# A change to a kernel

A Trainium2 kernel in raw Bass. Each change is traced through the code before it is run; then its result is given, and at the end why.

## The inputs

From the reference program:

~~~python
D_MODEL = 1024
BATCH = 1
SEQ = 256
DEPTH = 1
RET_HEADS = 4
RET_DK = 256
RET_DV = 512
RET_CHUNK = 128
RET_QK_W = RET_HEADS * RET_DK
RET_V_W = RET_HEADS * RET_DV
ATT_GROUPS = ((128, 1), (512, 4), (2048, 16))
N_ATT_GROUPS = len(ATT_GROUPS)
ATT_HEADS_PER_GROUP = 4
ATT_HEAD_DIM = 128
ATT_GROUP_W = ATT_HEADS_PER_GROUP * ATT_HEAD_DIM
N_ATT_HEADS = N_ATT_GROUPS * ATT_HEADS_PER_GROUP
REL_BUCKETS = 32
REL_MAX_DIST = 2048
D_FF = 4 * D_MODEL
N_BRANCHES = 2
RMS_EPS = 1e-6
GN_EPS = 1e-5
ROPE_BASE = 10000.0
IN_SIZES = ([RET_QK_W, RET_QK_W, RET_V_W, RET_V_W]
            + [ATT_GROUP_W] * (3 * N_ATT_GROUPS)
            + [D_MODEL] * N_BRANCHES)
IN_COLS = sum(IN_SIZES)
IN_OFFSETS = [sum(IN_SIZES[:i + 1]) for i in range(len(IN_SIZES) - 1)]
DEPTH_2 = 2
MLA_HEADS = 8
MLA_NOPE = 64
MLA_ROPE = 32
MLA_V = 64
MLA_Q_RANK = 256
MLA_KV_RANK = 128
Q_BLOCK = 128
POS_MAX_OFFSET = 4096
MLSTM_HEADS = 4
MLSTM_DH = 64
MLSTM_CHUNK = 64
M_INIT = -1e30
TOP_K = 2
def setup_inputs(seed=0):
    out = dict(first_inputs(seed))
    for name, value in second_inputs(seed + 1).items():
        if name != "x":
            out[name + "_2"] = value
    return out
def setup_inputs(seed=0):
    import zlib
    import numpy as np
    out = dict(_drawn_inputs(seed))
    spreads = {}
    factors = {'norm1_g': 3.435,
     'ret_gn_g': 5.767,
     'ret_gn_b': 5.675,
     'norm2_g': 2.747,
     'mla_q_norm_2': 8.0,
     'mla_kv_norm_2': 8.0,
     'mlstm_norm_2': 8.0,
     'ssd_conv_b_2': 8.0,
     'ssd_d_2': 8.0,
     'ssd_norm_2': 6.902,
     'router_group_b_2': 8.0,
     'router_expert_b_2': 7.161}
    for name, (base, spread) in spreads.items():
        noise = np.random.default_rng([zlib.crc32(name.encode()), seed]).standard_normal(out[name].shape)
        drawn = base * np.exp(spread * noise) if base else spread * noise
        out[name] = __import__('jax').numpy.asarray(drawn.astype(out[name].dtype))
    for name, factor in factors.items():
        out[name] = (out[name] * factor).astype(out[name].dtype)
    return out
~~~

## The kernel

This version passes the check below. Parts that the changes do not touch are left out, as marked.

~~~python
from contextlib import ExitStack
import concourse.bass as bass
import numpy as np
from concourse import mybir
F32 = mybir.dt.float32
F32R = mybir.dt.float32r
I32 = mybir.dt.int32
ALU = mybir.AluOpType
ACT = mybir.ActivationFunctionType
AX = mybir.AxisListType
P = 128
S = 256
TOK = S // P
D = 1024
KC = D // P
NT = 512
RH, RDK, RDV = 4, 256, 512
GROUPS = ((128, 1), (512, 4), (2048, 16))
AH, ADH = 4, 128
N_AH = len(GROUPS) * AH
BUCKETS, MAX_DIST = 32, 2048
# ... lines 22 to 33 left out
ROW_B, ROW_LO = 32, 64
NEG = -1e30
UNIT = 1024
SLOTS = 4
RAW = 8
PIECE = 2
UP = 4
# ... lines 41 to 43 left out
U_RET_IN = 0
# ... lines 45 to 49 left out
U_WO = U_ATT_OUT + 4
U_MLP = U_WO + 8
U_LAYERS = U_MLP + FF_TILES * 8
# ... lines 53 to 62 stand in the diff
def hidden_hi(e, q):
    return 4 * (e - 1) + 2 * q + 2
# ... lines 65 to 71 left out
PRE = 3
# ... lines 73 to 94 left out
T_H1 = 0
T_RET = T_H1 + 4
T_ATT = T_RET + 4 * RH
T_MERGE = T_ATT + 4
T_H2 = T_MERGE + 8
# ... lines 100 to 118 left out
HALVES = 2
# ... lines 120 to 139 left out
def head_at(p, after):
    q = p - after
# ... lines 142 to 148 stand in the diff
    return sum(k < n for k in DVE_LO)
def raw_slot(k):
    return k % (RAW - PIECE) if k < U_MIX else k % RAW
def raw_round(k):
    return k // (RAW - PIECE) + 1 if k < U_MIX else k // RAW + N_ADA - 1
def program(nc, A):
    ctx = ExitStack()
    with ctx:
# ... lines 157 to 160 left out
        def sem(name):
            return ctx.enter_context(nc.semaphore(name))
        w_raw = sb("w_raw", [P, RAW, UNIT])
        w_hi = sb("w_hi", [P, SLOTS, UNIT], F32R)
        w_lo = sb("w_lo", [P, SLOTS, UNIT], F32R)
        xT = sb("xT", [P, KC, 2, S], F32R)
        xT_hi, xT_lo = xT[:, :, 0, :], xT[:, :, 1, :]
# ... lines 168 to 170 left out
        x_sb = sb("x_sb", [P, TOK, D])
        mod = sb("mod", [P, 6 * D])
        ident = sb("ident", [P, P])
        with nc.sbuf_tensor("arena", [P, 20480], F32) as arena:
            pass
        arena_r = sb("arena_r", [P, 20480], F32R)
        scr = sb("scr", [P, 2, 384])
        sm = sb("sm", [P, 896])
        pos_i = sb("pos_i", [P, TOK], I32)
        og_i = sb("og_i", [P, EGROUPS + 1], I32)
        G = pb("G", [P, 2, NT])
# ... lines 182 to 195 stand in the diff
        lo_ready = sem("lo_ready")
        lo_dve = sem("lo_dve")
# ... lines 198 to 203 left out
        unit_used = sem("unit_used")
        t_ready = sem("t_ready")
        t_hi = sem("t_hi")
# ... lines 207 to 209 left out
        mod_sum = sem("mod_sum")
        mod_out = sem("mod_out")
# ... lines 212 to 214 left out
        bias_row = sem("bias_row")
        bias_rows_out = sem("bias_rows_out")
        sumsq_ready = sem("sumsq_ready")
        bias_stored = sem("bias_stored")
        h_ready = sem("h_ready")
# ... lines 220 to 273 left out
        t_lo = sem("t_lo")
        acc_ready = sem("acc_ready")
        ffn_h = sem("ffn_h")
        tab_split = sem("tab_split")
# ... lines 278 to 284 stand in the diff
        rs_ready = sem("rs_ready")
        acc_free = sem("acc_free")
# ... lines 287 to 333 left out
        qkT = arena[:, 12288:16384].rearrange("p (c s) -> p c s", s=S)
        W = arena[:, 16384:18432]
# ... lines 336 to 349 stand in the diff
        var = [sm[:, 16 + t:17 + t] for t in range(TOK)]
        ccol, csil = sm[:, 0:8], sm[:, 8:16]
# ... lines 352 to 453 left out
            return AC[:, 2 * tile_i + b, :].rearrange("p (c n) -> p c n", n=P)
        def spans(d):
# ... lines 456 to 463 stand in the diff
            def piece(at, s):
                src = A["w_stream"][at] if isinstance(at, int) else A["w_stream"][bass.ds(at, 1), :, :].rearrange("o p n -> p (o n)")
                sp.dma_start(w_raw[:, s * PIECE:(s + 1) * PIECE, :].rearrange("p u n -> p (u n)"), src).then_inc(raw_landed[s], 16)
            def lows_done(n):
                if n <= U_JOINED:
                    sp.wait_ge(lo_ready, n - of_dve(n))
                    if of_dve(n):
                        sp.wait_ge(lo_dve, of_dve(n))
                else:
# ... lines 473 to 504 stand in the diff
            sp.dma_start(inv_row, A["inv_freq"].partition_broadcast(P)).then_inc(pos_loaded, 16)
            sp.dma_start(pos_i[:, :], A["pos_col"]).then_inc(pos_loaded, 16)
            for r in range(1, U_MIX // (RAW - PIECE)):
                for s in range(2 if r == 1 else 0, n_ring):
                    if s == n_ring - 1:
                        sp.wait_ge(ada_used, ADA_FIRST + PIECE * r)
# ... lines 511 to 513 left out
                if r == 2:
                    sp.dma_start(arena[:, 18432:19968], A["const1"][:, 0:1536]).then_inc(decay_loaded, 16)
            for s in range(n_ring):
                if s == n_ring - 1:
                    sp.wait_ge(ada_used, ADA_FIRST + (N_ADA - 2) * KC)
                else:
                    sp.wait_ge(lo_ready, U_MIX - (RAW - PIECE) + PIECE * (s + 1))
# ... lines 521 to 525 left out
            def expert_piece(at, s):
                src = A["w_expert"][bass.ds(at, 1), :, :].rearrange("o p n -> p (o n)")
                sp.dma_start(w_raw[:, s * PIECE:(s + 1) * PIECE, :].rearrange("p u n -> p (u n)"), src).then_inc(raw_landed[s], 16)
            for l in range(LAYERS):
# ... lines 530 to 536 left out
                def first_units(at):
                    for u, done_sem in enumerate((unit_landed, raw_landed[0])):
                        src = A["w_expert"][bass.ds(at, 1), :, u * UNIT:(u + 1) * UNIT].rearrange("o p n -> p (o n)")
                        sp.dma_start(w_raw[:, u, :], src).then_inc(done_sem, 16)
# ... lines 541 to 556 left out
            for t in range(TOK):
                for b in range(HALVES):
                    cols = slice(b * NT, (b + 1) * NT)
                    sp.wait_ge(x_ready, HALVES * (LAYERS * TOK + t) + b + 1)
                    sp.dma_start(A["out"][0, t * P:(t + 1) * P, cols], x_sb[:, t, cols]).then_inc(out_stored, 16)
            sp.wait_ge(out_stored, 16 * TOK * HALVES)
        @block.gpsimd
        def _(pool):
            pool.memset(mod[:, 2 * D:], 0.0).then_inc(mod_cleared_b, 1)
            def lo(n, k, width):
                raw = raw_slot(n + k) if isinstance(n, int) else k % RAW
                pool.wait_ge(hi_ready, n + (k + 1))
                for a in range(0, UNIT, width):
                    cols = slice(a, a + width)
# ... lines 571 to 576 left out
            pool.wait_ge(bias_in_loaded, 32)
# ... lines 578 to 587 stand in the diff
                lo_round(i * RAW, UNIT // 2)
# ... lines 589 to 616 left out
        def _(act):
# ... lines 618 to 629 left out
            def his(a, b, n=0):
                for k in range(a, b):
                    hi(n, k)
# ... lines 633 to 652 left out
            def square(at, t, c):
                act.wait_ge(res_ready, at + HALVES * t + c + 1)
                act.activation(h_sb[:, t, c * NT:(c + 1) * NT], x_sb[:, t, c * NT:(c + 1) * NT], ACT.Square,
                               accum_out=ssq[:, HALVES * t + c:HALVES * t + c + 1]).then_inc(sumsq_ready, 1)
            def turn_hi_x(n, t, amid=None):
                for b in range(2):
                    if b == 1 and amid:
                        amid()
                    act.wait_ge(t_ready, n + b + 1)
                    act.activation(xT_hi[:, 4 * b:4 * b + 4, t * P:(t + 1) * P],
                                   T[:, b, :].rearrange("p (c n) -> p c n", n=P), ACT.Copy).then_inc(t_hi, 1)
            def activate(n_done):
                act.wait_ge(unit_used, n_done)
                act.activation(tile(0), G[:, :, :], ACT.Relu).then_inc(act_out, 1)
            def hidden_half(e, q):
                act.wait_ge(unit_used, done(U_MLP + UP + 8 * (e - 1) + 2 * (q + 1)))
                act.activation(hid_half[q], hid_banks(q)[:, :, S:], ACT.Copy).then_inc(hidden_act, 1)
            def hidden_round(e, q):
# ... lines 671 to 677 stand in the diff
            act.dma_start(tab[0:BUCKETS, :], A["rel_bias"]).then_inc(bias_in_loaded, 16)
            act.wait_ge(mod_cleared_b, 1)
# ... lines 680 to 712 stand in the diff
                def turned(q, tk):
                    act.wait_ge(rqk_ready, 2 * q + tk + 1)
# ... lines 715 to 727 stand in the diff
                    turned(q, tk)
                if 6 <= j < 6 + RH:
                    h = j - 6
                    act.wait_ge(ro_ready, h + 1)
                    act.activation(tile(h), AC[:, 2:4, :], ACT.Copy).then_inc(ro_out, 1)
                    his(U_RET_IN + UP * (j + 2), U_RET_IN + UP * (j + 2) + 1)
                    root(R_GN + h, sm[:, 32 + 2 * h:34 + 2 * h])
                if 8 <= j < N_RET_IN:
# ... lines 736 to 742 stand in the diff
                    return
                flat = A["rel_scratch"].rearrange("h p n -> h (p n)")[g * AH:(g + 1) * AH, :]
                for t, (c0, n) in enumerate(((0, P), (P, S))):
                    a = S - 1 - t * P
                    src = flat[:, a:a + P * (2 * S - 1)].rearrange("h (p n) -> p h n", n=2 * S - 1)[:, :, 0:n]
                    act.dma_start(rel[g][:, :, c0:c0 + n], src).then_inc(rel_loaded[g], 16)
            down_his(0, U_RET_OUT, T_RET, 2 * RH, load_bias)
            his(U_ATT_IN + SLOTS, POS0 - UP + SLOTS)
            for p in range(-UP, N_POS):
# ... lines 752 to 754 left out
                if k is not None:
# ... lines 756 to 758 left out
                    act.activation(a_e[:, k % 2, 0:P], scr[:, k % 2, 0:P], ACT.Exp, bias=anm[:, 2 * k:2 * k + 1],
                                   accum_out=aden[:, 2 * k:2 * k + 1])
                    act.activation(a_e[:, k % 2, P:384], scr[:, k % 2, P:384], ACT.Exp, bias=anm[:, 2 * k + 1:2 * k + 2],
                                   accum_out=aden[:, 2 * k + 1:2 * k + 2]).then_inc(ae_ready, 1)
# ... lines 763 to 1069 left out
        def _(pe):
            def mm3(out, xh, xl, wh, wl, start, stop):
                pe.matmul(out, xh, wh, start=start, stop=False)
                pe.matmul(out, xh, wl, start=False, stop=False)
                return pe.matmul(out, xl, wh, start=False, stop=stop)
            def low_half(n, k):
                if not isinstance(n, int) or n + k >= U_JOINED:
                    pe.wait_ge(lo_ready, n + (k + 1))
                elif k in DVE_LO:
                    pe.wait_ge(lo_dve, of_dve(k + 1))
                else:
                    pe.wait_ge(lo_ready, k + 1 - of_dve(k))
# ... lines 1082 to 1130 left out
            def up_normed(n, k, banks, tn, src, ready, at, turned=None, busy=(0, 0), late=0, width=NT):
                def half(t, u):
                    if u % (UP // HALVES) == 0:
                        pe.wait_ge(t_lo, tn + 2 * t + u // (UP // HALVES) + 1)
                turn_x(tn, 0, src, ready, at, busy)
                if turned:
                    turned()
                for u in range(UP):
                    if u == UP - 1:
                        turn_x(tn + 2, 1, src, ready, at + HALVES)
                        keep_busy(AC[:, 0, :], late)
                    half(0, u)
                    up_tile(n, k, u, 0, banks, None, width)
                for u in range(UP):
                    half(1, u)
                    up_tile(n, k, u, 1, banks, None, width)
# ... lines 1147 to 1193 left out
            def down_pairs(n, k, t, src, pairs, before=None, tail=True, tail4=None):
                for q in range(pairs + 1):
# ... lines 1196 to 1205 left out
                    if q >= 1:
                        pe.wait_ge(t_lo, t + 2 * q)
# ... lines 1208 to 1211 left out
            def hidden_up(e):
                for u in range(UP):
# ... lines 1214 to 1217 left out
                    elif u == 2:
                        pe.wait_ge(t_lo, T_MLP + TOK)
                    pe.wait_ge(lo_ready, k + 1)
                    bank, s = hid_banks(q)[:, b, :], k % SLOTS
                    for c in range(KC):
                        w = slice(c * P, (c + 1) * P)
                        pe.matmul(bank.rearrange("p (x n) -> p x n", x=2), w_hi[:, s, w], xT[:, c, :, :], start=c == 0, stop=False)
# ... lines 1225 to 1261 stand in the diff
                    pe.wait_ge(rope_done, j + 1)
                    if n >= 2:
# ... lines 1264 to 1276 left out
            def ret_out(h):
                b, v = h % 2, tile(4 + h)
                pe.wait_ge(rs_out, h + 1)
                if h >= 1:
                    pe.wait_ge(ro_out, h)
# ... lines 1282 to 1313 stand in the diff
                        pe.wait_ge(g_free, G_CREDIT + (j - 1 if j != 4 else 2))
                    else:
                        pe.wait_ge(rg_gated, j - 9)
                    up(0, U_RET_IN + j * UP, (G, AC)[j % 2])
# ... lines 1318 to 1377 left out
            pe.wait_ge(ao_out, N_AH)
# ... lines 1379 to 1385 left out
                pe.wait_ge(merged_ready, q // 2 + 1)
            down_pairs(0, U_ATT_OUT, T_ATT, lambda q: tile(0)[:, :, q * 256:(q + 1) * 256], 2, att_head)
# ... lines 1388 to 1394 stand in the diff
            hidden_up(1)
            down(0, U_MLP + 2 * UP, 4, True, False)
            for e in range(1, FF_TILES):
                k, y_hi, y_lo = U_MLP + 8 + 8 * e, hid_hi[e % 2], hid_lo[e % 2]
# ... lines 1399 to 1801 left out
        def _(dve):
# ... lines 1803 to 1812 left out
            def lo_x_half(n, t, b):
                dve.wait_ge(t_hi, n + b + 1)
                chunks, s = slice(4 * b, 4 * b + 4), slice(t * P, (t + 1) * P)
# ... lines 1816 to 1831 left out
            def half(c):
                return slice(c * NT, (c + 1) * NT)
# ... lines 1834 to 1840 left out
            def rms_var(at, t):
# ... lines 1842 to 1844 left out
                dve.tensor_scalar(var[t], var[t], 1.0 / D, 1e-6, ALU.mult, ALU.add).then_inc(var_ready, 1)
# ... lines 1846 to 1851 left out
            def read_tile(dst, banks, n_done):
                dve.wait_ge(unit_used, n_done)
# ... lines 1854 to 1858 left out
            def scaled(t, c, A1, dst):
                dve.scalar_tensor_tensor(dst, x_sb[:, t, half(c)], var[t], A1[:, half(c)], ALU.mult, ALU.mult)
            def shifted(t, c, sh, src):
                dve.tensor_tensor(h_sb[:, t, half(c)], src, mod[:, sh * D + c * NT:sh * D + (c + 1) * NT], ALU.add).then_inc(h_ready, 1)
            def dve_lo(i):
# ... lines 1864 to 1879 stand in the diff
                for s in range(s0, s1):
                    q = (i * KC + s) // PIECE - 2 * (RAW // PIECE)
                    raw = RAW - PIECE + s % PIECE
                    dve.wait_ge(raw_landed[raw // PIECE], 16 * (q + 2))
                    dve.scalar_tensor_tensor(m, w_raw[:, raw, :], csil[:, s:s + 1], m, ALU.mult, ALU.add).then_inc(ada_used, 1)
                    dep()
                if s1 == KC:
                    dve.memset(sm[:, 892:893], 0.0).then_inc(ada_summed, 1)
            dve.memset(mod[:, 0:2 * D], 0.0).then_inc(mod_cleared_a, 1)
            dve.memset(sm[:, 892:893], 0.0).then_inc(unit_used, SLOTS)
# ... lines 1890 to 1899 left out
            dve.tensor_copy(tab_hi, tab)
            dep()
# ... lines 1902 to 1932 stand in the diff
                dve.wait_ge(unit_used, done(ret_tile_end(j)))
# ... lines 1934 to 1954 left out
            def group_norm(h):
                o, cols = tile(h), slice(h * RDV, (h + 1) * RDV)
# ... lines 1957 to 1991 left out
            dve.wait_ge(decay_loaded, 16)
# ... lines 1993 to 1999 stand in the diff
            ret_in_tile(7)
# ... lines 2001 to 2014 left out
            dve.wait_ge(unit_used, done(U_JOINED))
            dve.memset(sm[:, 893:894], 0.0).then_inc(lo_ready, len(DVE_LO))
# ... lines 2017 to 2085 left out
            def acc_wait(n, n_done, t, c):
                if (t, c) != (TOK - 1, HALVES - 1):
                    dve.wait_ge(acc_ready, n + HALVES * t + c + 1)
                else:
                    dve.wait_ge(unit_used, n_done)
# ... lines 2091 to 2102 left out
            def gated_residual(g, t, c):
                tmp = AC_tok[:, t, half(c)]
# ... lines 2105 to 2111 stand in the diff
                gated_residual(g, t, c)
            def scaled_and_shifted(t):
                for c in range(HALVES):
                    scaled(t, c, norm2_row, AC_tok[:, t, half(c)])
# ... lines 2116 to 2668 left out
def weight_stream(a):
# ... lines 2670 to 2680 left out
    for l in range(LAYERS):
# ... lines 2682 to 2696 left out
        we = a["router_expert_w_2"][l].transpose(1, 0, 2).reshape(D, EXPERTS)
        router = np.concatenate([a["router_group_w_2"][l], we], axis=1)
        affine = np.concatenate([a[k][l].reshape(KC, P).T for k in ("ln1_g_2", "ln1_b_2")], axis=1)
        router = np.concatenate([router.reshape(KC, P, -1).transpose(1, 0, 2).reshape(P, -1), affine], axis=1)
# ... lines 2701 to 2708 stand in the diff
    units = np.concatenate([ada[:first], mixed.reshape(-1, PIECE, P, UNIT), units[n_first:]], axis=0)
    return by_piece(units)
def by_piece(units):
    return np.ascontiguousarray(units.reshape(-1, PIECE, P, UNIT).transpose(0, 2, 1, 3)).reshape(-1, P, PIECE * UNIT)
# ... lines 2713 to 2715 left out
        both = np.concatenate([a["expert_w_gate_2"][l], a["expert_w_up_2"][l]], axis=2)
        for w, down in zip(both, a["expert_w_down_2"][l]):
            parts += [up_units(w), down_units(down)]
    return by_piece(np.concatenate(parts, axis=0))
def bucket_of(dist):
    exact = BUCKETS // 2
    d = np.maximum(dist, 1).astype(np.float32)
    scale = np.float32(np.log(MAX_DIST / exact))
    large = exact + (np.log(d / np.float32(exact)) / scale * np.float32(BUCKETS - exact)).astype(np.int32)
    return np.where(dist < exact, dist, np.minimum(large, BUCKETS - 1))
def shape_constants():
# ... lines 2727 to 2732 left out
    half = RDK // 2
# ... lines 2734 to 2759 left out
def kernel(**inputs):
# ... lines 2761 to 2763 left out
    arrays = shape_constants()
    arrays["w_stream"] = weight_stream(a)
    arrays["w_expert"] = expert_pieces(a)
    arrays["slot_iota"] = np.arange(1, S + 1, dtype=np.float32)
# ... lines 2768 to 2776 stand in the diff
                            ("ln1_g_2", "ln1_b_2", "ln2_g_2", "ln2_b_2", "mla_q_norm_2", "mla_kv_norm_2", "mlstm_gate_bias_2",
                             "ssd_dt_bias_2", "ssd_a_log_2", "ssd_d_2", "ssd_norm_2", "mlstm_norm_2", "router_group_b_2",
                             "router_expert_b_2")]) for l in range(LAYERS)]
    arrays["rows2"] = np.stack(rows + rows[-1:])
# ... lines 2781 to 2783 left out
    arrays = {n: np.ascontiguousarray(v) for n, v in arrays.items()}
    nc = bacc.Bacc("TRN2", target_bir_lowering=False, num_devices=1)
    A = {n: nc.dram_tensor(n, v.shape, mybir.dt.from_np(v.dtype), kind="ExternalInput").ap() for n, v in arrays.items()}
    A["rel_scratch"] = nc.dram_tensor("rel_scratch", (N_AH, P + 1, NT), F32, kind="Internal").ap()
    A["out"] = nc.dram_tensor("out", a["x"].shape, F32, kind="ExternalOutput").ap()
# ... lines 2789 to 2791 left out
~~~

## The check

Each version is built for the chip and then run in the instruction-level simulator with its race detector on. The run must end, and the outputs must be finite and agree with the reference within bounds. A version can fail by a data race, a semaphore race, a deadlock, NaN or inf, wrong values, a read of memory that it has not written, or a refusal by the build. The simulator fills memory that was never written with NaN and refuses most reads of bytes that still belong to an earlier tile.

## Change 1, to the kernel above

~~~diff
--- before.py
+++ after.py
@@ -53,10 +53,12 @@
 ADA_ORDER = (1, 0, 2, 3, 4, 5)
 N_ADA = len(ADA_ORDER)
 U_MIX = 16 * 6
-ADA_DVE = (range(0, KC), range(3, KC))
-ADA_PE = range(0, 3)
-ADA_FIRST = sum(len(r) for r in ADA_DVE)
-DVE_LO = [U_RET_IN, U_RET_IN + 2 * SLOTS] + [U_RET_IN + UP * j - 1 for j in (11, 12, 13)]
+QUARTERS = 4
+QC = KC // QUARTERS
+QW = 2 * QC * P
+ADA_FIRST = QUARTERS * KC
+N_SUMMED = QUARTERS - 2
+DVE_LO = [U_RET_IN, U_RET_IN + 10] + [U_RET_IN + UP * j - 1 for j in (11, 12, 13)]
 U_JOINED = U_ATT_FIRST + UP
 def half_out(e, q):
     return 4 * (e - 1) + 2 * q + 1
@@ -142,7 +144,7 @@
     g, h = q // PER_GROUP, q % PER_GROUP // 2
     return g * AH + h if q >= 0 and q % 2 == 0 and g < len(GROUPS) and h < AH else None
 def first_unit(j, u):
-    return U_RET_IN + 2 * PRE * (u // 2) + 2 * j + u % 2
+    return U_RET_IN + PRE * u + j
 def ret_tile_end(j):
     return first_unit(j, UP - 1) + 1 if j < PRE else U_RET_IN + (j + 1) * UP
 def of_dve(n):
@@ -182,14 +184,14 @@
         AC = pb("AC", [P, 4, NT])
         T = pb("T", [P, 2, NT])
         AC_tok = AC[:, :, :].rearrange("p (t c) n -> p t (c n)", t=TOK)
-        half_landed = [sem("half_landed%d" % q) for q in range(KC // PIECE)]
+        quarter_landed = [sem("quarter_landed%d" % q) for q in range(2 * 2)]
         raw_landed = [sem("raw_landed%d" % s) for s in range(RAW // PIECE)]
         c_loaded = sem("c_loaded")
         mod_cleared_a = sem("mod_cleared_a")
         ada_b_loaded = sem("ada_b_loaded")
         ada_used = sem("ada_used")
         x_loaded = sem("x_loaded")
-        norm1_loaded = sem("norm1_loaded")
+        rstd_done = sem("rstd_done")
         ident_loaded = sem("ident_loaded")
         cst_loaded = sem("cst_loaded")
         pos_loaded = sem("pos_loaded")
@@ -278,7 +280,7 @@
         onehot_round = sem("onehot_round")
         decay_loaded = sem("decay_loaded")
         scale_sum = sem("scale_sum")
-        scale_out = sem("scale_out")
+        h_turned = sem("h_turned")
         ada_summed = sem("ada_summed")
         rope_done = sem("rope_done")
         rs_out = sem("rs_out")
@@ -336,14 +338,18 @@
         decay = arena[:, 18432:19968].rearrange("p (h n) -> p h n", h=RH)
         cosR = arena[:, 19968:20224].rearrange("p (t n) -> p t n", t=TOK)
         sinR = arena[:, 20224:20480].rearrange("p (t n) -> p t n", t=TOK)
-        half_home = [arena[:, a:a + UNIT] for a in (0, 1024, 12288, 13312, 14336, 15360, 2048, 5120)]
-        mod1 = mod[:, 0:2 * D].rearrange("p (c v n) -> p c v n", c=HALVES, v=2)
+        quarter_home = [w_raw[:, a:a + PIECE, :].rearrange("p u n -> p (u n)") for a in (4, 6)]
+        quarter_home += [arena[:, a:a + PIECE * UNIT] for a in (12288, 14336, 7680, 9728, 1536, 3584)]
+        mod1 = mod[:, 0:QUARTERS * QW].rearrange("p (q n) -> p q n", q=QUARTERS)
+        xs = W.rearrange("p (t n) -> p t n", t=TOK)
+        h_full = arena[:, 11776:12288]
+        a_col, s_col, g_col = [sm[:, a:a + KC] for a in (336, 344, 352)]
         onehot = arena[0:BUCKETS + 1, 0:1536].rearrange("p (g n) -> p g n", g=len(GROUPS))
-        onehot_r = arena_r[0:BUCKETS + 1, 13312:14848].rearrange("p (g n) -> p g n", g=len(GROUPS))
-        tab_hi, tab_lo = [arena_r[0:BUCKETS + 1, a:a + N_AH] for a in (14848, 14848 + N_AH)]
+        onehot_r = arena_r[0:BUCKETS + 1, 18432:19968].rearrange("p (g n) -> p g n", g=len(GROUPS))
+        tab_hi, tab_lo = [arena_r[0:BUCKETS + 1, a:a + N_AH] for a in (5632, 5632 + N_AH)]
         tab = sm[0:BUCKETS + 1, 480:480 + N_AH]
-        row_banks = [T[:, 0, :], T[:, 1, :]] + [AC[:, b, :] for b in range(2)]
-        bias_vec = arena[:, 6144:12288].rearrange("p (h n) -> p h n", h=N_AH)
+        row_banks = [AC[0:AH, 1 + g, :] for g in range(len(GROUPS))]
+        bias_vec = arena[0:AH, 6144:7680].rearrange("p (g n) -> p g n", g=len(GROUPS))
         h_sb = arena[:, 3072:5120].rearrange("p (t n) -> p t n", t=TOK)
         ones_col = sm[:, 894:895]
         norm2_row = arena[:, 12288:13312]
@@ -456,8 +462,10 @@
             return ((0, 0, S), (1, P, S)) if d == 0 else ((0, 0, P), (1, 0, S))
         def done(n):
             return n + SLOTS
-        def turn_bank(c, t):
-            return (AC[:, 2 + t, :], T[:, t, :])[c]
+        def turn_bank(q):
+            return T[:, q % 2, :]
+        def sum_cols(q):
+            return T[:, (q + 1) % 2, 0:2 * QC]
         turned_at = {2: (0,), 3: (1,), 4: (2, 3)}
         @block.sync
         def _(sp):
@@ -473,32 +481,31 @@
                     sp.wait_ge(lo_ready, n)
             n_ring = RAW // PIECE
             sp.dma_start(ccol, A["c_col"]).then_inc(c_loaded, 16)
-            for s in range(n_ring):
-                piece(s, s)
-                if s == 0:
-                    sp.wait_ge(mod_cleared_a, 1)
-                    sp.dma_start(mod[0:1, 0:2 * D], A["b_ada"][:, 0:2 * D]).then_inc(ada_b_loaded, 16)
-                if s == 1:
-                    sp.dma_start(x_sb[:, :, :], A["x"].rearrange("b (t p) d -> p (b t) d", p=P)).then_inc(x_loaded, 16)
-            sp.dma_start(W[:, 0:D], A["norm1_g"].partition_broadcast(P)).then_inc(norm1_loaded, 16)
+            sp.dma_start(x_sb[:, :, :], A["x"].rearrange("b (t p) d -> p (b t) d", p=P)).then_inc(x_loaded, 16)
+            piece(0, 2)
+            sp.wait_ge(mod_cleared_a, 1)
+            sp.dma_start(mod[0:1, 0:2 * D], A["b_ada"][:, 0:2 * D]).then_inc(ada_b_loaded, 16)
+            piece(1, 3)
+            sp.dma_start(g_col, A["norm1_g"]).then_inc(ident_loaded, 16)
             sp.dma_start(ident[:, :], A["identity"]).then_inc(ident_loaded, 16)
-            def first_weights(s):
-                sp.wait_ge(ada_used, PIECE * (s + 1))
-                piece(2 * n_ring + s, s)
-            def second_half(q):
-                for s in range(PIECE):
-                    sp.dma_start(half_home[PIECE * q + s], A["w_stream"][n_ring + q][:, s * UNIT:(s + 1) * UNIT]).then_inc(half_landed[q], 16)
-            sp.wait_ge(onehot_round, len(GROUPS))
-            second_half(0)
-            first_weights(0)
-            first_weights(1)
-            sp.wait_ge(bias_row, N_AH)
-            for q in range(1, KC // PIECE):
-                second_half(q)
-            first_weights(2)
-            for s in range(2):
-                lows_done(PIECE * (s + 1))
-                piece(3 * n_ring + s, s)
+            def first_units(s):
+                for u in range(PIECE):
+                    sp.dma_start(w_raw[:, s * PIECE + u, :], A["w_stream"][2 * n_ring + s][:, u * UNIT:(u + 1) * UNIT]).then_inc(raw_landed[s], 16)
+            def quarter(q):
+                for h in range(2):
+                    sp.dma_start(quarter_home[2 * q + h], A["w_stream"][2 * q + h]).then_inc(quarter_landed[2 * (q % 2) + h], 16)
+            first_units(0)
+            first_units(1)
+            quarter(1)
+            sp.wait_ge(ada_used, KC // 2)
+            piece(2 * n_ring + 2, 2)
+            quarter(2)
+            lows_done(PIECE)
+            piece(3 * n_ring, 0)
+            sp.wait_ge(ada_used, 2 * KC)
+            quarter(3)
+            lows_done(2 * PIECE)
+            piece(3 * n_ring + 1, 1)
             sp.dma_start(arena[:, 19968:20480], A["const1"][:, 1536:2048]).then_inc(cst_loaded, 16)
             sp.wait_ge(ada_used, KC)
             piece(3 * n_ring - 1, n_ring - 1)
@@ -578,10 +585,6 @@
             for g in range(len(GROUPS)):
                 pool.tensor_copy(onehot_r[:, g, :], onehot[:, g, :]).then_inc(onehot_round, 1)
             for k in range(U_MIX):
-                if k == 1:
-                    pool.wait_ge(h_ready, TOK)
-                if k == 7:
-                    pool.wait_ge(h_ready, HALVES * TOK)
                 if k not in DVE_LO:
                     lo(0, k, UNIT // 2)
             with pool.Fori(U_MIX // RAW, U_ATT_OUT // RAW) as i:
@@ -671,7 +674,7 @@
                 act.wait_ge(hidden_dve, hidden_ready(e, q))
                 act.activation(hid_hi[e % 2][:, 2 * q:2 * q + 2, :], hid[q], ACT.Copy).then_inc(hidden_act, 1)
             def mod_rows(i):
-                act.wait_ge(mod_sum, i + 1)
+                act.wait_ge(mod_sum, i - 1)
                 v = ADA_ORDER[i]
                 act.activation(mod[:, v * D:(v + 1) * D].rearrange("p (b n) -> p b n", b=2), G[:, :, :], ACT.Copy).then_inc(mod_out, 1)
             act.dma_start(onehot, A["onehot"]).then_inc(bias_in_loaded, 16)
@@ -680,33 +683,31 @@
             act.dma_start(mod[0:1, 2 * D:], A["b_ada"][:, 2 * D:]).then_inc(ada_b2_loaded, 16)
             act.wait_ge(c_loaded, 16)
             act.activation(csil, ccol, ACT.Silu).then_inc(c_ready, 1)
-            for h in range(N_AH):
-                act.wait_ge(bias_row, h + 1)
-                act.activation(bias_vec[:, h, :], row_banks[h % len(row_banks)], ACT.Copy).then_inc(bias_rows_out, 1)
             act.wait_ge(x_loaded, 16)
             for t in range(TOK):
-                i = act.activation(h_sb[:, t, :], x_sb[:, t, :], ACT.Square, accum_out=sm[:, 16 + t:17 + t])
+                i = act.activation(xs[:, t, :], x_sb[:, t, :], ACT.Square, accum_out=sm[:, 16 + t:17 + t])
             i.then_inc(sumsq_ready, 1)
             root(0, sm[:, 16:18])
-            def half_rows(c, shift, scale):
-                act.wait_ge(scale_sum, c + 1)
-                act.activation(mod1[:, c, 1, :], scale, ACT.Copy).then_inc(scale_out, 1)
-                act.wait_ge(mod_sum, c + 1)
-                act.activation(mod1[:, c, 0, :], shift, ACT.Copy).then_inc(mod_out, 1)
-            def turned_half(c):
-                for t in range(TOK):
-                    act.wait_ge(t_ready, T_H1 + HALVES * c + t + 1)
-                    act.activation(xT_hi[:, 4 * c:4 * c + 4, t * P:(t + 1) * P],
-                                   turn_bank(c, t).rearrange("p (c n) -> p c n", n=P), ACT.Copy).then_inc(t_hi, 1)
-            half_rows(0, AC[:, 2, :], AC[:, 3, :])
-            act.wait_ge(ident_loaded, 16)
+            act.wait_ge(rstd_done, 1)
+            for t in range(TOK):
+                act.activation(xs[:, t, :], x_sb[:, t, :], ACT.Copy, scale=var[t]).then_inc(h_ready, HALVES)
+            def turned_quarter(q):
+                act.wait_ge(h_turned, q + 1)
+                act.activation(xT_hi[:, QC * q:QC * (q + 1), :], h_full.rearrange("p (c n) -> p c n", n=S), ACT.Copy).then_inc(t_hi, 1)
             his(U_RET_IN, U_RET_IN + 1)
-            turned_half(0)
-            his(U_RET_IN + 1, U_RET_IN + 2 * SLOTS)
-            half_rows(1, T[:, 0, :], T[:, 1, :])
-            act.wait_ge(bias_rows_out, N_AH)
-            act.dma_start(A["rel_scratch"][:, 0:P, :].rearrange("h p n -> p h n"), bias_vec).then_inc(bias_stored, 16)
-            turned_half(1)
+            turned_quarter(0)
+            his(U_RET_IN + 1, U_RET_IN + 2)
+            for g in range(len(GROUPS)):
+                act.wait_ge(bias_row, g + 1)
+                act.activation(bias_vec[:, g, :], row_banks[g], ACT.Copy).then_inc(bias_rows_out, 1)
+            his(U_RET_IN + 2, U_RET_IN + PRE + 2)
+            for q in range(1, QUARTERS):
+                turned_quarter(q)
+                his(U_RET_IN + PRE * q + 2, U_RET_IN + min(PRE * (q + 1) + 2, PRE * UP - 1))
+            act.wait_ge(bias_rows_out, len(GROUPS))
+            for g in range(len(GROUPS)):
+                act.dma_start(A["rel_scratch"][g * AH:(g + 1) * AH, 0:P, :],
+                              bias_vec[:, g, :].unsqueeze(1).to_broadcast([AH, P, NT])).then_inc(bias_stored, 16)
             for j in range(1, N_RET_IN + 1):
                 early = 1 if 7 <= j < 7 + RH else 0
                 copies = [(q, tk) for q in turned_at.get(j, ()) for tk in range(TOK)]
@@ -715,13 +716,13 @@
                     act.activation(qkT[:, 4 * q:4 * (q + 1), tk * P:(tk + 1) * P],
                                    T[:, tk, :].rearrange("p (c n) -> p c n", n=P), ACT.Copy).then_inc(rqk_out, 1)
                 last = U_RET_IN + UP * (j + 2)
-                his(U_RET_IN + UP * (j + 1) + early, last - 1)
+                his(U_RET_IN + max(UP * (j + 1) + early, PRE * UP - 1), last - 1)
                 if len(copies) > TOK:
                     for q, tk in copies[:TOK]:
                         turned(q, tk)
                 his(last - 1, last)
                 if j == 5:
-                    act.wait_ge(h_ready, HALVES * TOK)
+                    act.wait_ge(t_lo, T_H1 + QUARTERS)
                     act.dma_start(mod[:, 0:2048], A["gn_g"].partition_broadcast(P)).then_inc(gn_loaded, 16)
                     act.dma_start(W, A["gn_b"].partition_broadcast(P)).then_inc(gn_loaded, 16)
                 for q, tk in copies[-TOK:]:
@@ -736,7 +737,7 @@
                     act.wait_ge(unit_used, done(U_RET_IN + UP * (j + 1)))
                     act.activation(tile(j), (G, AC)[j % 2][:, 0:2, :], ACT.Silu).then_inc(rg_gated, 1)
             act.wait_ge(y_ready, RH)
-            act.wait_ge(bias_stored, 16)
+            act.wait_ge(bias_stored, 16 * len(GROUPS))
             def load_bias(q):
                 g = q // 2
                 if q % 2 or g >= len(GROUPS):
@@ -1225,37 +1226,37 @@
                         i = pe.matmul(bank[:, 0:S], w_lo[:, s, w], xT_hi[:, c, :], start=False, stop=c == KC - 1)
                     i.then_inc(unit_used, 1)
             pe.wait_ge(tab_split, 1)
-            def bias_row_of(h):
-                if h >= len(row_banks):
-                    pe.wait_ge(bias_rows_out, h - len(row_banks) + 1)
-                pe.wait_ge(onehot_round, h // AH + 1)
+            def bias_rows_of(g):
+                pe.wait_ge(onehot_round, g + 1)
                 for half_tab in (tab_hi, tab_lo):
-                    i = pe.matmul(row_banks[h % len(row_banks)], half_tab[:, h:h + 1].to_broadcast([BUCKETS + 1, P]), onehot_r[:, h // AH, :],
+                    i = pe.matmul(row_banks[g], half_tab[:, g * AH:(g + 1) * AH], onehot_r[:, g, :],
                                   start=half_tab is tab_hi, stop=half_tab is tab_lo)
                 i.then_inc(bias_row, 1)
             def mod_sums(i):
                 v = ADA_ORDER[i]
-                pe.wait_ge(ada_summed, i + 1)
-                if i:
-                    pe.wait_ge(mod_out, i)
+                pe.wait_ge(ada_summed, N_SUMMED + i + 1)
+                if i > 2:
+                    pe.wait_ge(mod_out, i - 2)
                 for b in range(2):
                     k = pe.matmul(G[:, b, :], ones_col.to_broadcast([P, P]), mod[:, v * D + b * NT:v * D + (b + 1) * NT], start=True, stop=True)
                 k.then_inc(mod_sum, 1)
-            def half_chunk(s, shift, scale):
-                pe.wait_ge(half_landed[s // PIECE], 16 * PIECE)
-                for v, out in ((1, scale), (0, shift)):
-                    pe.matmul(out, csil[:, s:s + 1].to_broadcast([P, P]), half_home[s][:, v * NT:(v + 1) * NT], start=s == ADA_PE[0], stop=False)
-            def half_sums(c, shift, scale):
-                pe.wait_ge(ada_summed, c + 1)
-                for v, out, done_sem in ((1, scale, scale_sum), (0, shift, mod_sum)):
-                    pe.matmul(out, ones_col.to_broadcast([P, P]), mod1[:, c, v, :], start=c == 0, stop=True).then_inc(done_sem, 1)
-            for h in range(N_AH):
-                bias_row_of(h)
-            for k in range(2):
-                pe.matmul(G[:, 1, :], ones_col.to_broadcast([P, P]), csil[:, 0:1].to_broadcast([P, NT]), start=True, stop=True)
-            pe.wait_ge(bias_rows_out, N_AH)
-            half_sums(0, AC[:, 2, :], AC[:, 3, :])
-            half_chunk(0, T[:, 0, :], T[:, 1, :])
+            def quarter_turn(q):
+                for i in range(QC):
+                    for t in range(TOK):
+                        c = QC * q + i
+                        o = pe.transpose(turn_bank(q)[:, i * S + t * P:i * S + (t + 1) * P], xs[:, t, c * P:(c + 1) * P], ident[:, :])
+                o.then_inc(t_ready, 1)
+            def quarter_sums(q):
+                pe.wait_ge(ada_summed, q + 1)
+                for i in range(2 * QC):
+                    o = pe.matmul(sum_cols(q)[:, i:i + 1], mod1[:, q, i * P:(i + 1) * P], ones_col, start=True, stop=True)
+                o.then_inc(scale_sum, 1)
+            for g in range(len(GROUPS)):
+                bias_rows_of(g)
+            pe.wait_ge(ident_loaded, 32)
+            pe.wait_ge(h_ready, HALVES * TOK)
+            quarter_turn(0)
+            quarter_sums(0)
             def ret_turn(j):
                 for tk in range(TOK):
                     n = 2 * j + tk
@@ -1282,32 +1283,24 @@
                 pe.matmul(AC[:, 2, :], scr[:, b, 0:P], v[:, 0, :], start=True, stop=True)
                 pe.matmul(AC[:, 3, :], scr[:, b, P:S], v[:, 0, :], start=True, stop=False)
                 pe.matmul(AC[:, 3, :], scr[:, b, S:S + P], v[:, 1, :], start=False, stop=True).then_inc(ro_ready, 1)
-            pe.wait_ge(ident_loaded, 16)
-            pe.wait_ge(bias_rows_out, N_AH)
             pre_banks = (G, AC[:, 0:2, :], AC[:, 2:4, :])
-            for c in range(HALVES):
-                for t in range(TOK):
-                    pe.wait_ge(h_ready, TOK * c + t + 1)
-                    for q in range(4):
-                        i = pe.transpose(turn_bank(c, t)[:, q * P:(q + 1) * P], h_sb[:, t, c * NT + q * P:c * NT + (q + 1) * P], ident[:, :])
-                    i.then_inc(t_ready, 1)
+            for u in range(QUARTERS):
+                pe.wait_ge(t_lo, T_H1 + u + 1)
                 for j in range(PRE):
-                    for u in (2 * c, 2 * c + 1):
-                        k = first_unit(j, u)
-                        if (c, j, u) == (0, 0, 1):
-                            for s in (1, 2):
-                                half_chunk(s, T[:, 0, :], T[:, 1, :])
-                        if (c, j, u) == (0, PRE - 1, 1):
-                            half_sums(1, T[:, 0, :], T[:, 1, :])
-                        low_half(0, k)
-                        for t in range(TOK):
-                            if j == 0 and u == 2 * c:
-                                pe.wait_ge(t_lo, T_H1 + TOK * c + t + 1)
-                            for q in range(2):
-                                ch, w = 2 * u + q, slice(q * NT, (q + 1) * NT)
-                                i = mm3(pre_banks[j][:, t, :], xT_hi[:, ch, t * P:(t + 1) * P], xT_lo[:, ch, t * P:(t + 1) * P],
-                                        w_hi[:, k % SLOTS, w], w_lo[:, k % SLOTS, w], ch == 0, ch == KC - 1)
-                        i.then_inc(unit_used, 1)
+                    k = first_unit(j, u)
+                    if u == 0 and j == 1:
+                        pe.wait_ge(bias_rows_out, len(GROUPS))
+                    low_half(0, k)
+                    for t in range(TOK):
+                        for q in range(QC):
+                            ch, w = QC * u + q, slice(q * NT, (q + 1) * NT)
+                            i = mm3(pre_banks[j][:, t, :], xT_hi[:, ch, t * P:(t + 1) * P], xT_lo[:, ch, t * P:(t + 1) * P],
+                                    w_hi[:, k % SLOTS, w], w_lo[:, k % SLOTS, w], ch == 0, ch == KC - 1)
+                        if t == 0 and j == PRE - 1 and u + 1 < QUARTERS:
+                            quarter_sums(u + 1)
+                    i.then_inc(unit_used, 1)
+                    if j == 0 and u + 1 < QUARTERS:
+                        quarter_turn(u + 1)
             for j in range(PRE - 1, N_RET_IN):
                 if j >= PRE:
                     if j < 10:
@@ -1388,7 +1381,7 @@
             pe.wait_ge(merged_ready, HALVES)
             down_pairs(0, U_WO, T_MERGE, lambda q: tile(10 + q // 2)[:, :, q % 2 * 256:(q % 2 + 1) * 256], 4, merged_head)
             mod_sums(5)
-            up_normed(0, U_MLP, G, T_H2, h_sb, h_ready, HALVES * TOK, lambda: pe.wait_ge(mod_out, N_ADA), (2, 3))
+            up_normed(0, U_MLP, G, T_H2, h_sb, h_ready, HALVES * TOK, lambda: pe.wait_ge(mod_out, N_ADA - 2), (2, 3))
             keep_busy(T[:, 0, :], 15)
             pe.wait_ge(ffn_h, 1)
             turn(T_MLP, tile(1), 4)
@@ -1864,16 +1857,14 @@
                 k = DVE_LO[i]
                 dve.wait_ge(hi_ready, k + 1)
                 dve.tensor_tensor(w_lo[:, k % SLOTS, :], w_raw[:, raw_slot(k), :], w_hi[:, k % SLOTS, :].bitcast(F32), ALU.subtract).then_inc(lo_dve, 1)
-            def ada_half(c):
-                m = mod[:, c * D:(c + 1) * D]
-                for s in ADA_DVE[c]:
-                    if c == 0:
-                        dve.wait_ge(raw_landed[s // PIECE], 16)
-                    else:
-                        dve.wait_ge(half_landed[s // PIECE], 16 * PIECE)
-                    dve.scalar_tensor_tensor(m, half_home[s] if c else w_raw[:, s, :], csil[:, s:s + 1], m, ALU.mult, ALU.add).then_inc(ada_used, 1)
+            def ada_quarter(q, h):
+                dve.wait_ge(quarter_landed[2 * (q % 2) + h] if q else raw_landed[2 + h], 32 if q == 3 else 16)
+                for s in range(KC // 2):
+                    dve.scalar_tensor_tensor(mod1[:, q, :], quarter_home[2 * q + h][:, s * QW:(s + 1) * QW],
+                                             csil[:, h * KC // 2 + s:h * KC // 2 + s + 1], mod1[:, q, :], ALU.mult, ALU.add).then_inc(ada_used, 1)
                     dep()
-                dve.memset(sm[:, 892:893], 0.0).then_inc(ada_summed, 1)
+                if h == 1:
+                    dve.memset(sm[:, 892:893], 0.0).then_inc(ada_summed, 1)
             def ada(i, s0, s1):
                 v = ADA_ORDER[i]
                 m = mod[:, v * D:(v + 1) * D]
@@ -1902,31 +1893,33 @@
             dve.tensor_tensor(tab_lo, tab, tab_hi.bitcast(F32), ALU.subtract).then_inc(tab_split, 1)
             dve.wait_ge(c_ready, 1)
             dve.wait_ge(ada_b_loaded, 16)
-            ada_half(0)
+            ada_quarter(0, 0)
             dve.wait_ge(sumsq_ready, 1)
             rstd(0, sm[:, 16:18], 1.0 / D, 1e-6)
-            dve.wait_ge(norm1_loaded, 16)
-            def first_normed(c):
-                A1 = W[:, half(c)]
-                dve.wait_ge(scale_out, c + 1)
-                dve.scalar_tensor_tensor(A1, mod1[:, c, 1, :], 1.0, A1, ALU.add, ALU.mult)
-                dep()
-                for t in range(TOK):
-                    scaled(t, c, W[:, 0:D], h_sb[:, t, half(c)])
-                dep()
-                dve.wait_ge(mod_out, c + 1)
-                for t in range(TOK):
-                    dve.tensor_tensor(h_sb[:, t, half(c)], h_sb[:, t, half(c)], mod1[:, c, 0, :], ALU.add).then_inc(h_ready, 1)
-                if c == 0:
-                    dve_lo(0)
-                for t in range(TOK):
-                    dve.wait_ge(t_hi, T_H1 + TOK * c + t + 1)
-                    chunks, s = slice(4 * c, 4 * c + 4), slice(t * P, (t + 1) * P)
-                    dve.tensor_tensor(xT_lo[:, chunks, s], turn_bank(c, t).rearrange("p (c n) -> p c n", n=P),
-                                      xT_hi[:, chunks, s].bitcast(F32), ALU.subtract).then_inc(t_lo, 1)
-            first_normed(0)
-            ada_half(1)
-            first_normed(1)
+            dve.memset(sm[:, 892:893], 0.0).then_inc(rstd_done, 1)
+            ada_quarter(0, 1)
+            dve.wait_ge(ident_loaded, 32)
+            def turned_quarter(q):
+                cols = slice(QC * q, QC * (q + 1))
+                dve.wait_ge(scale_sum, q + 1)
+                dve.scalar_tensor_tensor(a_col[:, cols], sum_cols(q)[:, QC:2 * QC], 1.0, g_col[:, cols], ALU.add, ALU.mult)
+                dve.tensor_copy(s_col[:, cols], sum_cols(q)[:, 0:QC])
+                dep()
+                for i in range(QC):
+                    c = QC * q + i
+                    o = dve.tensor_scalar(h_full[:, i * S:(i + 1) * S], turn_bank(q)[:, i * S:(i + 1) * S],
+                                          a_col[:, c:c + 1], s_col[:, c:c + 1], ALU.mult, ALU.add)
+                o.then_inc(h_turned, 1)
+                dep()
+                dve.wait_ge(t_hi, T_H1 + q + 1)
+                dve.tensor_tensor(xT_lo[:, cols, :], h_full.rearrange("p (c n) -> p c n", n=S),
+                                  xT_hi[:, cols, :].bitcast(F32), ALU.subtract).then_inc(t_lo, 1)
+            dve_lo(0)
+            turned_quarter(0)
+            for q in range(1, QUARTERS):
+                for h in range(2):
+                    ada_quarter(q, h)
+                turned_quarter(q)
             dve_lo(1)
             dve.wait_ge(cst_loaded, 16)
             def rotate(j):
@@ -1993,7 +1986,7 @@
             decayed(0)
             decayed(1)
             ada_piece(4)
-            dve.wait_ge(bias_stored, 16)
+            dve.wait_ge(bias_stored, 16 * len(GROUPS))
             ret_in_tile(6)
             group_norm(0)
             decayed(2)
@@ -2105,7 +2098,7 @@
                 dve.tensor_tensor(tmp, tmp, mod[:, g * D + c * NT:g * D + (c + 1) * NT], ALU.mult)
                 dep()
                 dve.tensor_tensor(x_sb[:, t, half(c)], x_sb[:, t, half(c)], tmp, ALU.add).then_inc(res_ready, 1)
-            dve.wait_ge(mod_out, N_ADA - 1)
+            dve.wait_ge(mod_out, N_ADA - 3)
             norm_scale(4, norm2_row, norm2_loaded)
             def next_residual(g, n, n_done, t, c):
                 acc_wait(n, n_done, t, c)
@@ -2701,8 +2694,9 @@
         parts.append(padded(router[None], UNIT))
     units = np.concatenate(parts, axis=0).reshape(-1, RAW, P, UNIT)
     ada = a["w_ada"][0].reshape(KC, P, N_ADA, D).transpose(2, 0, 1, 3)[list(ADA_ORDER)]
-    halves = a["w_ada"][0].reshape(KC, P, N_ADA, HALVES, NT)[:, :, 0:2].transpose(3, 0, 1, 2, 4).reshape(HALVES, KC, P, D)
-    ada = np.concatenate([halves, ada[2:]], axis=0)
+    quarters = a["w_ada"][0].reshape(KC, P, N_ADA, QUARTERS, QC * P)[:, :, 0:2].transpose(3, 0, 1, 2, 4)
+    quarters = quarters.reshape(QUARTERS, KC // 2, 2, P, QW).transpose(0, 1, 3, 2, 4).reshape(-1, KC, P, UNIT)
+    ada = np.concatenate([quarters, ada[2:]], axis=0)
     units, ada = units.reshape(-1, PIECE, P, UNIT), ada.reshape(-1, PIECE, P, D)
     first, n_first = 2 * RAW // PIECE, U_MIX // PIECE
     mixed = np.concatenate([units[:n_first].reshape(-1, RAW // PIECE - 1, PIECE, P, UNIT), ada[first:, None]], axis=1)
@@ -2768,9 +2762,10 @@
     arrays["c_col"] = a["c"].reshape(KC, P).T
     arrays["x"] = a["x"]
     arrays["rel_bias"] = a["rel_bias"]
-    first_b = a["b_ada"][:, 0:2 * D].reshape(-1, 2, HALVES, NT).transpose(0, 2, 1, 3).reshape(-1, 2 * D)
+    first_b = a["b_ada"][:, 0:2 * D].reshape(-1, 2, QUARTERS, QC * P).transpose(0, 2, 1, 3).reshape(-1, 2 * D)
     arrays["b_ada"] = np.concatenate([first_b, a["b_ada"][:, 2 * D:]], axis=1)
-    for name, src in (("norm1_g", "norm1_g"), ("norm2_g", "norm2_g"), ("norm_f_g", "norm_f_g"), ("gn_g", "ret_gn_g"), ("gn_b", "ret_gn_b")):
+    arrays["norm1_g"] = a["norm1_g"].reshape(KC, P).T
+    for name, src in (("norm2_g", "norm2_g"), ("norm_f_g", "norm_f_g"), ("gn_g", "ret_gn_g"), ("gn_b", "ret_gn_b")):
         arrays[name] = a[src].reshape(-1)
     arrays["pos_col"] = a["positions_2"].reshape(TOK, P).T
     rows = [np.concatenate([a[n][l].reshape(-1) for n in
~~~

### Trace

1. The hunks in order.
 - Constants: ADA_DVE and ADA_PE go; QUARTERS=4, QC=2, QW=512, ADA_FIRST=32 (was 13), N_SUMMED=2, and DVE_LO[1]=10 (was 8).
 - `first_unit` becomes 3u+j.
 - Semaphores: `quarter_landed`×4, `rstd_done` and `h_turned` replace `half_landed`, `norm1_loaded` and `scale_out`.
 - Homes: quarters in w_raw 4..7 and arena; `xs` on W; `h_full` 11776..12287; onehot_r 18432..19967; tab_hi 5632; bias_vec 6144..7679 on 4 partitions; row_banks AC 1..3.
 - SP load order is new; pool drops two h_ready waits; ACT, PE and DVE preludes are new; mod_sum/mod_out thresholds shift by 2; bias_stored becomes 48; host layouts change.

2. Quarter homes. Quarter 0 is w_raw 4..7 through raw_landed[2] and [3], quarter 1 is 12288..16383, quarter 2 is 7680..11775, quarter 3 is 1536..5631. The onehot source is 0..1535, tab_hi and tab_lo 5632..5655, bias_vec 6144..7679, h_full 11776..12287, W 16384..18431. None of these overlap. Onehot_r at 18432..19967 is later overwritten by `decay`, loaded in the r==2 pass of SP.

3. Is the decay load ordered after the PE reads of onehot_r? SP at r==2 follows `ada_used` waits at ADA_FIRST + PIECE·1 = 34. DVE reaches 32 only after ada_quarter(3,1), which follows turned_quarter(2), which waits scale_sum 3. PE issues quarter_sums(0) after the bias rows, and matmuls complete in program order by the skill page on TensorE. The bias matmuls precede scale_sum 1, so the chain closes. The cst load at 19968 does not touch onehot_r.

4. ada_used counts. Each ada_quarter(q,h) increments 4 times, 8 per quarter, 32 in all. SP waits KC//2=4 before piece 10 into slot 2 (w_raw 4,5): quarter(0,0) read those in its four ops. It then waits `ada_used >= KC` for piece(3·4−1=11, 3): eight ops cover quarter 0. The wait 2·KC=16 precedes quarter(3).

5. quarter_landed. Index 2·(q%2)+h: q=1 uses [2],[3]; q=2 uses [0],[1] at 16; q=3 uses [2],[3] at 32. Quarter 3 is issued only after ada_used 16, by which time DVE has waited 16 on both [2] and [3], so the two DMAs on one semaphore never mix. This closes.

6. Quarter(3) overwrites 1536..5631. Former h_sb is unused here. Quarter(2) at 7680..11775 is free. Onehot at 0..1535 is read by pool only, and no quarter covers it.

7. raw_landed counts. Slot 0 formerly held piece 0 (16) and then piece 8 (32). Now first_units(0) issues two DMAs of 16 each, total 32 after landing. The two DMAs share one semaphore. The ACT `hi` code, lines 618 to 629, is left out. Raw_round(k) for k<96 is k//6+1; round 0 gives 1, and the expected wait is 16·(1+1)=32 for the first weights, matching. Unit 0 waits 32, meaning both DMAs landed. Slot 1: the same, 32. Slot 2: quarter-0 piece 16, then piece 10 makes 32. Slot 3: 16, then piece 11 makes 32. DVE waits `raw_landed[3] >= 16*(q+2)` with q=(i·8+s)//2−8; at i=2,s=0 q=0 gives 32, which agrees. Next, piece(3·n_ring=12,0) gives slot 0 48.

8. Do the increments to slot 2 mix? Piece(10,2) is issued after ada_used 4, which follows DVE's wait at 16. Piece 11 follows ada_used 8. DVE's raw_landed[2]>=16 precedes the first and its raw_landed[3]>=16 the second. For slot 0, piece 12 follows lows_done(2), which follows hi waits at 32. Closed.

9. lows_done(2): of_dve(2)=1, so lo_ready>=1 and lo_dve>=1. Unit 0 belongs to DVE, unit 1 to pool. lows_done(4): lo_ready>=3. SP blocks on these before issuing quarter(3), piece 13, cst and piece 11. Is there a cycle? Unit slots w_hi number 4, unit_used starts at 4. Units 0..3 need their slots free. ACT hi(0) comes before turned_quarter(0), hi(1), then bias_row copies, then hi(2..4). Hi(4) needs w_raw slot 2 piece 10 (ada_used 4, issued early) and unit_used of unit 0, which needs t_lo 1. DVE gives that after dve_lo(0) and turned_quarter(0). PE's unit 1 (j=1) waits bias_rows_out 3, given by ACT before hi(2). Closed.

10. ACT order continues: hi(2..4), turned_quarter(1), hi(5..7), turned_quarter(2), hi(8..10), turned_quarter(3), hi(11−1...): for q=3 the range is 11 to min(14,11), empty. For q=2, 8 to 11. His at j=1 start at max(8,11)=11, last−1=11: none; then his(11,12). Contiguous. Turned_quarter(1) waits h_turned 2: DVE needs quarter 1 data (12288), scale_sum 2. PE emits quarter_sums(1) inside unit 2 (j=2,u=0), needing low_half(2): pool. Hi(2) is before. Hi(4) needs unit_used for unit 0. Hi(5), raw slot 5%6... raw slot 5 is w_raw 5 from piece 10. Hi(6) maps to raw slot 0, piece 12, issued after lows_done(2); hi(7) the same; hi(8) needs piece 13, raw slots 2,3, issued after SP passes ada_used 16 and lows_done(4).

11. Is ada_used 16 reachable before hi(8)? It needs ada_quarter(1,·), before turned_quarter(1). Hi(5..7) then turned_quarter(2) waits h_turned 3: ada_quarter(2) data was issued before lows_done(2). Quarter 3 needs ada_used 16 only. Hi(10) maps to raw slot 4, piece 2·... w_stream[14] into slot 2, issued in the Fori-like r==1 loop from s=2. That loop's s=n_ring−1 is an element later; s=2 needs lows on units 4,5.

12. Before s=2, SP runs cst, then `wait_ge(ada_used, KC)`, piece 11. Those are met. Unit 10 is now DVE's: dve_lo(1) runs after turned_quarter(3), waiting hi_ready 11. ACT does hi(10) before turned_quarter(3), but hi(10) needs w_hi slot 2, thus unit 6 used: unit 6 is u=2,j=0, needing t_lo 3. Fine. Unit 9 is pool's; hi(9) needs unit 5. PE unit 9 (u=3,j=0) needs t_lo 4; unit 10 needs lo_dve 2. DVE gives it. Hi(11) needs unit 7. Closed.

13. Pool order: `lo` for k skips 10 and continues to 11 after hi_ready 12. w_lo slot 2 for unit 10 is written by DVE after unit 6's PE read, implied by hi_ready 11. The SP wait for pieces covering unit 10, lines 511 to 513, is left out but uses lows_done with of_dve, which counts 10.

14. T banks. turn_bank(0)=T0, sum_cols(0)=T1[0:4]; turn_bank(1)=T1, sum_cols(1)=T0. Does quarter_turn(1) overwrite T1 while DVE reads sum_cols(0)? It follows unit 0's matmuls, which wait t_lo 1, after DVE's reads of both banks. Quarter_sums(1) writes T0 after t_lo 1. Quarter_turn(2) writes T0 after unit 3 waits t_lo 2. Closed. ACT reads only h_full, not T.

15. Start flags in T: transposes into T1 after sum_cols; each sum column matmul has start and stop, one column each. Clearing bits does not clear data, so the columns stay. Quarter 0's sum in T1 and transpose in T0 are separate banks.

16. h_full reuse: DVE writes it for q+1 after its own t_lo read of q and after t_hi q+1. No `dep()` follows the xT_lo subtraction before the next turned_quarter, but ada_quarter steps with `dep()` intervene. The op `tensor_scalar` in PSUM-in, fp32 out is legal.

17. a_col, s_col and g_col at sm 336..359: other owners are in left-out lines. The `tab` view is 480. DVE's `var[t]` scale on ACT comes after rstd_done, whose memset follows rstd; rstd's final `dep()` is in lines left out. g_col comes via ident_loaded 32, waited by both PE and DVE.

18. The matmul sum: `pe.matmul(sum_cols[:, i], mod1[:, q, i*P:...], ones_col)` gives out[m]=Σ_p mod1[p,m]. Columns 0,1 shift and 2,3 scale, since QW holds [v0 256, v1 256]. DVE uses QC:2QC for scale. N=1 with float32 is legal. The bias b_ada sits in row 0 only, reordered quarter-wise with v inside, as mod1. Host quarters: axes (q, kc, p, v, n), reshaped to (q,2,?): `reshape(4, 4, 2, P, 512)` pairs chunks (2a,2a+1) and transposes to (q,a,P,2,512), giving (q·a..., ) 1024-wide units: unit a holds chunks 2a and 2a+1. Reshape(-1, 8, P, 1024) gives 2×8 units, by_piece pairs two, so piece 2q+h holds chunks 4h..4h+3. DVE's csil index h·4+s agrees.

19. Stream count: quarters 16 units = 8 pieces, first 8 pieces are ada[:8], and w_stream[8+s] are the units, agreeing with `2*n_ring+s`.

20. mod_sum shift: mod_rows(2) waits 1; mod_sums(2) needs ada_summed 5. DVE increments: four quarters, then ada 2 gives 5. mod_out before mod_sums(i) is i−2. DVE N_ADA−3=3 covers ADA indices 2,3,4. Correct. x rows: T_H1 had 4 t_hi/t_lo counts, and four quarters give 4. T_H1 t_ready: old 4 increments (two per half), while now quarter_turn gives one each, 4. h_ready old total: 4; now ACT gives HALVES per t, 4. Closed.

21. t_ready has no waiter among quarters: DVE reads turn_bank(q) after scale_sum q+1. In order, quarter_turn(q) precedes quarter_sums(q) on PE and completions follow program order, so T is ready. A race detector honouring PE order accepts it, as single increments imply.

22. sumsq: Square writes xs, then Copy writes xs again on ACT, after rstd_done, which follows sumsq_ready. The first Square, t=0, has no increment of its own, but is ordered by ACT's completion. W earlier held nothing. gn_b into W waits t_lo 4; PE's transposes of xs precede. gn_g into mod 0:2048 waits likewise; the PE sums precede it.

23. AC bank 1..3 and pre_banks. G is unit 0's bank and unaffected by bias rows; unit 1 writes AC 0..1 after bias_rows_out 3. The bias matmul has M=4 partitions and N=512, all within limits. Stored bias: ACT DMA source `bias_vec[:, g].unsqueeze(1).to_broadcast([4,128,512])` to rel_scratch rows [4,128,512]. Zero step in dim 1 is a source broadcast, which the Trainium skill allows. Slowest dim is 4.

24. Later users of 6144..7679 wait bias_stored: DVE waits 48 before ret_in_tile(6), as before at 16. Old bias_vec spanned 6144..12287 on all partitions, so the new area is a subset. 18432 and 5632 are new; tiles over 1536..5631 (old h_sb 3072, homes 2048, 5120) are written by ACT or DVE after the quarters were read.

25. qkT at 12288..16383 is written after quarter 1 is read by DVE; rotation outputs follow on DVE. ACT's writes of the turned tiles into qkT wait on rqk_ready, after DVE. The riskiest access is SP's reuse of w_raw slots 2 and 3, closed by `sp.wait_ge(ada_used, KC // 2)` and `sp.wait_ge(ada_used, KC)`; next is T's bank alternation, closed by the `t_lo` wait. No fault is found in the printed lines, so the forecast is a pass, with residual risk in the unprinted sm owners and raw waits.

Verdict before the run: it passes the check (chance of passing: 70 in 100).

### Result

The version passed the check.

## Why change 1 passed

A near version failed with a data race:

~~~text
PsumBankConflict: PSUM bank conflict (core 0): DVE READ(T) and the earlier Activation READ(T) both use PSUM bank 6, partitions 0-31, and nothing orders them: the earlier instruction is Activation instruction #12 and engine DVE is only synchronized with Activation instructions through #10.
Prior Instruction I-1890 : ACT Activation out=[dt.float32r@xT_set+512:[[4096, 128], [1, 256]]] in=[dt.float32@T_set+256:[[1024, 128], [1, 256]], dt.float32@sm_set+345:[[896, 128], [1, 1]], dt.float32@sm_set+337:[[896, 128], [1, 1]], 0] func=ActivationFunctionType.Identity  update:S[t_hi]++1
[cut]
~~~

From that version to this one:

~~~diff
--- before.py
+++ after.py
@@ -281,5 +281,5 @@
         decay_loaded = sem("decay_loaded")
         scale_sum = sem("scale_sum")
-        scale_out = sem("scale_out")
+        h_turned = sem("h_turned")
         ada_summed = sem("ada_summed")
         rope_done = sem("rope_done")
@@ -693,11 +693,6 @@
                 act.activation(xs[:, t, :], x_sb[:, t, :], ACT.Copy, scale=var[t]).then_inc(h_ready, HALVES)
             def turned_quarter(q):
-                act.wait_ge(t_ready, T_H1 + q + 1)
-                act.wait_ge(scale_out, q + 1)
-                for i in range(QC):
-                    c = QC * q + i
-                    o = act.activation(xT_hi[:, c, :], turn_bank(q)[:, i * S:(i + 1) * S], ACT.Identity,
-                                       bias=s_col[:, c:c + 1], scale=a_col[:, c:c + 1])
-                o.then_inc(t_hi, 1)
+                act.wait_ge(h_turned, q + 1)
+                act.activation(xT_hi[:, QC * q:QC * (q + 1), :], h_full.rearrange("p (c n) -> p c n", n=S), ACT.Copy).then_inc(t_hi, 1)
             his(U_RET_IN, U_RET_IN + 1)
             turned_quarter(0)
@@ -1909,10 +1904,11 @@
                 dve.wait_ge(scale_sum, q + 1)
                 dve.scalar_tensor_tensor(a_col[:, cols], sum_cols(q)[:, QC:2 * QC], 1.0, g_col[:, cols], ALU.add, ALU.mult)
-                dve.tensor_copy(s_col[:, cols], sum_cols(q)[:, 0:QC]).then_inc(scale_out, 1)
+                dve.tensor_copy(s_col[:, cols], sum_cols(q)[:, 0:QC])
                 dep()
                 for i in range(QC):
                     c = QC * q + i
-                    dve.tensor_scalar(h_full[:, i * S:(i + 1) * S], turn_bank(q)[:, i * S:(i + 1) * S],
-                                      a_col[:, c:c + 1], s_col[:, c:c + 1], ALU.mult, ALU.add)
+                    o = dve.tensor_scalar(h_full[:, i * S:(i + 1) * S], turn_bank(q)[:, i * S:(i + 1) * S],
+                                          a_col[:, c:c + 1], s_col[:, c:c + 1], ALU.mult, ALU.add)
+                o.then_inc(h_turned, 1)
                 dep()
                 dve.wait_ge(t_hi, T_H1 + q + 1)
~~~

The easiest place to break is the modulate step on the transposed quarter in `T`. In this version `turned_quarter` on DVE is the only prelude reader of that bank. It writes `h_full` in SBUF, and `o.then_inc(h_turned, 1)` releases ACT. ACT waits `h_turned, q + 1` and copies `h_full` into `xT_hi`, so it never touches `T` there. PE reuses each bank only after `pe.wait_ge(t_lo, T_H1 + u + 1)`, which follows DVE's reads.

The near version had ACT read `turn_bank(q)` itself. ACT waited `scale_out`, which DVE raised at the `s_col` copy, before DVE's own `tensor_scalar` reads of the same bank. Nothing then ordered the two engines. The message names ACT's read at `T_set+256`, with bias `sm_set+345` and scale `sm_set+337`. That is i=1 of quarter 0, in `T[:, 0, :]`. The DVE instruction is not named; it is likely the `tensor_scalar` on that bank.

The rule comes from the message, and the skill page on PSUM agrees: two engines on one bank and quadrant collide even when both only read. It reports error 1004 and mostly wrong data for ScalarE and VectorE reads together. This kernel's near version on a chip: not run.

The trace in hindsight. The forecast was right. Step 14 decided it: "ACT reads only h_full, not T", true of the quarter prelude, with the `t_lo` waits ordering PE. The trace did not say that two reads alone collide, and step 25 ranked the `w_raw` reuse above `T`.

Step 9 is false in "SP blocks on these before issuing quarter(3)" as far as `lows_done(4)` goes. `quarter(3)` follows `lows_done(PIECE)`, which is 2, and the wait for 16; `lows_done(2 * PIECE)` comes after it. Step 11's "Quarter 3 needs ada_used 16 only" is false for the same reason: in SP's program order `lows_done(PIECE)` also stands before `quarter(3)`.

Steps 7, 8, 11, 12, 13, 17 and 24 lean on left-out lines: `hi`, the SP ring loop, the owners of `sm` and later arena users. The pass settles these doubts for the simulator only.

To carry over. When a change lets ScalarE and VectorE both consume one PSUM tile, check that some semaphore orders their reads of the same bank and quadrant. Releasing one engine before the other's last read, with nothing that orders that read after the released engine's, leaves a conflict even with no write.
